# A change to a kernel

A Trainium2 kernel in Tile. Each change is traced through the code before it is run; then its result is given, and at the end why.

## The inputs

From the reference program:

~~~python
D_MODEL = 2048
BATCH = 1
SEQ = 256
DEPTH = 1
HEAD_DIM = 128
N_HEADS_A = 8
N_HEADS_B = 8
D_A = N_HEADS_A * HEAD_DIM
D_B = N_HEADS_B * HEAD_DIM
D_MIX = D_A + D_B
IDX_HEADS = 16
IDX_DIM = 64
DSA_TOPK_MAX = 256
MOBA_BLOCK = 256
MOBA_TOPK_MAX = 3
DSA_Q_CHUNK = 64
MOBA_Q_CHUNK = 16
RMS_EPS = 1e-6
NEG_INF = -1e30
COL_WIDTHS = [D_A, D_A, D_A, D_A,
              IDX_HEADS * IDX_DIM, IDX_DIM, IDX_HEADS,
              D_B, D_B, D_B, D_B]
D_IN = sum(COL_WIDTHS)
COL_SPLITS = [int(s) for s in np.cumsum(COL_WIDTHS)[:-1]]
CHUNK = 64
N_META = 16
D_ATTN = D_MODEL // 2
ATTN_HEADS = D_ATTN // HEAD_DIM
POOL_WINDOWS = (2, 4, 8, 16)
N_POOL_GROUPS = len(POOL_WINDOWS)
D_POOL = D_MODEL // 2
POOL_GROUP_DIM = D_POOL // N_POOL_GROUPS
D_FF = 11 * D_MODEL // 4
CONV_WIDTH = 3
Q_BLOCK = 128
EPS = 1e-6
SPLIT_SIZES = (D_ATTN, D_ATTN, D_ATTN, ATTN_HEADS, D_POOL, D_MODEL, D_MODEL)
SPLIT_IDX = tuple(int(i) for i in np.cumsum(SPLIT_SIZES)[:-1])
def setup_inputs(seed=0):
    out = dict(first_inputs(seed))
    for name, value in second_inputs(seed + 1).items():
        if name != "x":
            out[name + "_2"] = value
    return out
def setup_inputs(seed=0):
    import zlib
    import numpy as np
    out = dict(_drawn_inputs(seed))
    spreads = {}
    factors = {'b_ada': 5.698,
     'g_norm': 4.213,
     'q_norm_a': 8.0,
     'k_norm_a': 8.0,
     'k_norm_idx': 5.832,
     'q_norm_b': 8.0,
     'k_norm_b': 8.0,
     'mix_pre_g_2': 3.045,
     'mix_post_g_2': 13.31,
     'ffn_pre_g_2': 9.49,
     'ffn_conv_b_2': 10.053,
     'ffn_post_g_2': 20.787}
    for name, (base, spread) in spreads.items():
        noise = np.random.default_rng([zlib.crc32(name.encode()), seed]).standard_normal(out[name].shape)
        drawn = base * np.exp(spread * noise) if base else spread * noise
        out[name] = __import__('jax').numpy.asarray(drawn.astype(out[name].dtype))
    for name, factor in factors.items():
        out[name] = (out[name] * factor).astype(out[name].dtype)
    return out
~~~

## The kernel

This version passes the check below. Parts that the changes do not touch are left out, as marked.

~~~python
from contextlib import ExitStack
import numpy as np
import concourse.bass as bass
import concourse.bacc as bacc
import concourse.tile as tile
from concourse import mybir
from concourse._compat import with_exitstack
from concourse.bass_utils import run_bass_kernel_spmd
F32 = mybir.dt.float32
F32R = mybir.dt.float32r
BF16 = mybir.dt.bfloat16
AF = mybir.ActivationFunctionType
ALU = mybir.AluOpType
AX = mybir.AxisListType
PSUM = bass.MemoryType.PSUM
RAW, HI, LO, PAIRS = 8, 4, 4, 44
P = 128
D = 2048
KC = D // P
T = 256
NM = 16
TM = T + NM
Q0 = NM - 2
TQ = TM - Q0
H = 8
IH, ID = 16, 64
TOPK = 64
EPS = 1e-6
FF = 11 * D // 4
NFF = FF // P
NHALF = 2
FH = NFF // NHALF
KS = (3, 4, 4, 5)
KGROUPS = tuple((sum(KS[:j]), n) for j, n in enumerate(KS))
BIG = 1e33
NEG = -1e30
GONE = -3e38
SLOPES = [2.0 ** -(i + 1) for i in range(H)]
WINDOWS = (2, 4, 8, 16)
TMB = [("ka", 1024), ("qa", 0), ("va", 2048), ("kb", 6224), ("qb", 5200)]
C_ZA, C_QI, C_KI, C_VB, C_ZB = 3072, 4096, 5120, 7248, 8272
VEC = {}
def _vec_layout():
    at = 0
    for name, n in (("bada", 48), ("gnorm", 16), ("qna", 1), ("kna", 1), ("kni", 1), ("qnb", 1), ("knb", 1),
                    ("pre", 16), ("bq", 8), ("bk", 8), ("bv", 8), ("bf", 1), ("bu", 8), ("bga", 16), ("bgp", 16),
                    ("psc", 8), ("post", 16), ("fpre", 16), ("cw", 3 * 88), ("cb", 88)):
        VEC[name] = (at, n)
        at += n
    return at
NVEC = _vec_layout()
def pack(inp):
# ... lines 53 to 59 left out
    def fm(w):
        k, n = w.shape
        t = w.reshape(k // 1024, 8, P, n // P, P)
        return t.transpose(3, 0, 2, 1, 4).reshape(n // P, k // 1024, P, 1024)
    def tk(w):
        k, n = w.shape
        return w.reshape(k // P, P, n // 512, 512).transpose(2, 0, 1, 3)
# ... lines 67 to 88 left out
    vec = np.zeros((P, NVEC), f)
    def put(name, v):
        at, n = VEC[name]
        v = np.asarray(v)
        if v.shape[0] % P == 0:
            vec[:, at:at + n] = v.reshape(n, P).T
        else:
            vec[:v.shape[0], at] = v
    put("bada", a["b_ada"][0])
    put("gnorm", a["g_norm"][0])
    put("qna", a["q_norm_a"][0])
    put("kna", a["k_norm_a"][0])
    put("kni", np.concatenate([a["k_norm_idx"][0]] * 2))
    put("qnb", a["q_norm_b"][0])
# ... lines 103 to 115 left out
    put("cb", a["ffn_conv_b_2"][0])
    out["cT"] = a["c"][0].reshape(KC, P).T
    out["vec"] = vec
    return {k: np.ascontiguousarray(v) for k, v in out.items()}
@with_exitstack
def tile_hybrid_layers(ctx: ExitStack, tc: tile.TileContext, i: dict, out: bass.AP, dbg=None):
    nc = tc.nc
    dbg = dbg or (lambda *a: None)
    cp = ctx.enter_context(tc.tile_pool(name="const", bufs=1))
    wp = ctx.enter_context(tc.tile_pool(name="weights", bufs=1))
    up = ctx.enter_context(tc.tile_pool(name="pairs", bufs=PAIRS))
    sp = ctx.enter_context(tc.tile_pool(name="small", bufs=2))
    pm = ctx.enter_context(tc.tile_pool(name="pm", bufs=4, space=PSUM))
    pS = ctx.enter_context(tc.tile_pool(name="ps", bufs=2, space=PSUM))
    pT = ctx.enter_context(tc.tile_pool(name="pt", bufs=2, space=PSUM))
    keep = tc.keep_in_program_order
    def pair(name, shape=(P, 2, TM), dt=F32):
        return up.tile(list(shape), dt, name=name, tag="pair")
    def bank(name, f=2):
        return pair(name, (P, f, 512 // f))
    def tmp(name):
        return sp.tile([P, TM], F32, name=name, tag="tmp", bufs=4)
    def big(name):
        return sp.tile([P, 432], F32, name=name, tag="big", bufs=4)
    def ps_mm():
        return pm.tile([P, 512], F32, name="mm", tag="mm")
    def ps_s():
        return pS.tile([P, 512], F32, name="sc", tag="s")
    def ps_t():
        return pT.tile([P, 512], F32, name="tp", tag="t")
    def wraw(src, n=1024):
        r_ = wp.tile([P, 1024], F32, name="wr", tag="wr", bufs=RAW)
        d = r_[:, :n]
        if len(src.shape) == 3:
            d = d.rearrange("p (a b) -> p a b", a=src.shape[1])
        nc.sync.dma_start(d, src)
        return r_
    def wload(src, n=1024):
        r_ = wraw(src, n)
        h = wp.tile([P, 1024], F32R, name="wh", tag="wh", bufs=HI)
        lo = wp.tile([P, 1024], F32R, name="wl", tag="wl", bufs=LO)
        nc.scalar.copy(h[:, :n], r_[:, :n])
        nc.vector.tensor_tensor(lo[:, :n], r_[:, :n], h[:, :n].bitcast(F32), op=ALU.subtract)
        return h, lo
    def act_pair():
        t = pair("ap", dt=F32R)
        return t[:, 0, :], t[:, 1, :]
    def split(src, n):
        h, lo = act_pair()
        nc.scalar.copy(h[:, :n], src)
        nc.vector.tensor_tensor(lo[:, :n], src, h[:, :n].bitcast(F32), op=ALU.subtract)
        return h, lo
    def split_scaled(src, col, n):
        h, lo = act_pair()
        nc.scalar.activation(h[:, :n], src, AF.Copy, scale=col)
        nc.vector.scalar_tensor_tensor(lo[:, :n], src, col, h[:, :n].bitcast(F32), op0=ALU.mult, op1=ALU.subtract)
        return h, lo
    def mm3(ps, l, r_, start, stop):
        if len(l) == 1 or len(r_) == 1:
            nc.tensor.matmul(ps, l[-1], r_[-1], start=start, stop=stop)
            return
        nc.tensor.matmul(ps, l[0], r_[0], start=start, stop=False)
        nc.tensor.matmul(ps, l[0], r_[1], start=False, stop=False)
        nc.tensor.matmul(ps, l[1], r_[0], start=False, stop=stop)
    def cut(t, s):
        return tuple(x[:, s] for x in t)
    def fm_chunk(tiles, acts, n, first=0, m=P, off=0):
        ps = ps_mm()
        total = sum(t[1] for t in tiles)
        at = 0
        for src, nk in tiles:
            w = wload(src, nk * m)
            for j in range(nk):
                mm3(ps[:m, :n], cut(w, slice(j * m, (j + 1) * m)), cut(acts[first + at], slice(off, off + n)),
                    at == 0, at == total - 1)
                at += 1
        return ps
    def square(src, n):
        q = tmp("sq")[:, :n]
        nc.scalar.activation(q, src, AF.Square)
        return q
    def sumsq_add(ssum, src, n, first):
        if first:
            nc.scalar.activation(ssum[:, :n], src, AF.Square)
        else:
            nc.vector.tensor_tensor(ssum[:, :n], ssum[:, :n], square(src, n), op=ALU.add)
    def hold_clock(src, n):
        ps = ps_mm()
        for _ in range(n):
            nc.tensor.matmul(ps[:, :src.shape[-1]], ones, src, start=True, stop=True)
    def rsqrt_of(parts, count, n, ps=None, warm=0):
        ps = (ps_t() if ps is None else ps)[:, :n]
        for j, q in enumerate(parts):
            nc.tensor.matmul(ps, ones, q[:, :n], start=j == 0, stop=j == count - 1)
        y = sp.tile([P, TM], F32, name="rinv", tag="rinv", bufs=2)[:, :n]
        v_ = tmp("rv")[:, :n]
        t = tmp("rt")[:, :n]
        nc.scalar.activation(t, ps, AF.Ln, bias=eps, scale=1.0 / D)
        nc.scalar.activation(y, t, AF.Exp, scale=-0.5)
        nc.vector.tensor_scalar(v_, ps, 1.0 / D, EPS, op0=ALU.mult, op1=ALU.add)
        if warm:
            hold_clock(v_, warm)
        nc.vector.tensor_tensor(t, y, y, op=ALU.mult)
        nc.vector.scalar_tensor_tensor(t, t, -0.5, v_, op0=ALU.mult, op1=ALU.mult)
        nc.vector.scalar_tensor_tensor(y, t, 1.5, y, op0=ALU.add, op1=ALU.mult)
        return y
    def warm_ln():
        tc.keep_in_program_order(nc.scalar.preload_act_table_set("natural_log_exp_and_others"))
    def ssum_tile():
        return sp.tile([P, TM], F32, name="ss", tag="ss", bufs=2)
    r = cp.tile([P, KC, TM], F32, name="r")
    vec = cp.tile([P, NVEC], F32, name="vec")
    sc = cp.tile([P, 2, KC], F32, name="sc")
    nc.scalar.preload_act_table_set("exp_and_others")
    nc.sync.dma_start(sc[:, 0, :], i["cT"])
    nc.gpsimd.dma_start(vec, i["vec"])
    def v(name, j=0, n=1):
        at = VEC[name][0] + j
        return vec[:, at:at + n]
    ones = cp.tile([P, P], F32, name="ones")
    nc.vector.memset(ones, 1.0)
    eps = cp.tile([P, 1], F32, name="eps")
    nc.vector.memset(eps, EPS)
    ident = cp.tile([P, P], F32, name="ident")
    nc.gpsimd.memset(ident, 1.0)
    nc.gpsimd.affine_select(ident, ident, pattern=[[-1, P]], compare_op=ALU.is_equal, fill=0.0, base=0, channel_multiplier=1)
    ps = ps_t()
    for _ in range(8):
        nc.tensor.matmul(ps[:, :P], ones, ones, start=True, stop=True)
    nc.scalar.activation(sc[:, 1, :], sc[:, 0, :], AF.Tanh, scale=0.5)
    nc.vector.scalar_tensor_tensor(sc[:, 1, :], sc[:, 1, :], 1.0, sc[:, 0, :], op0=ALU.add, op1=ALU.mult)
    cB = cp.tile([P, 2, 1024], F32, name="cB")
    for j in range(4):
        ps = ps_mm()
        for q in range(4):
            k = 4 * j + q
            nc.tensor.matmul(ps[:, q * P:q * P + P], sc[:, 1, k:k + 1].to_broadcast([P, P]), ident, start=True, stop=True)
        nc.vector.tensor_scalar(cB[:, j // 2, (j % 2) * 512:(j % 2) * 512 + 512], ps, 0.5, None, op0=ALU.mult)
    neghalf = cp.tile([P, 16], F32, name="neghalf")
    nc.gpsimd.memset(neghalf, -0.5)
    HALF = (slice(0, 128), slice(128, 384))
    dist = pair("dist", (P, 384))
    for b, s in enumerate(HALF):
        n = s.stop - s.start
        nc.gpsimd.iota(dist[:, s], pattern=[[-1, n]], base=128 * b, channel_multiplier=1, allow_small_or_imprecise_dtypes=True)
        nc.gpsimd.affine_select(dist[:, s], dist[:, s], pattern=[[-1, n]], compare_op=ALU.is_ge, fill=BIG, base=128 * b, channel_multiplier=1)
    mod = cp.tile([P, 48], F32, name="mod")
    mpart = cp.tile([P, 48, 3], F32, name="mpart")
    qg = cp.tile([P, 2], F32, name="qg")
    nc.gpsimd.tensor_scalar(mpart[:, :, 2], v("bada", 0, 48), 0.0, None, op0=ALU.add)
    nc.gpsimd.tensor_scalar(mpart[:, 16:32, 2], mpart[:, 16:32, 2], 1.0, None, op0=ALU.add)
    nc.vector.tensor_scalar(qg[:, 0:1], v("qna"), P ** -0.5, None, op0=ALU.mult)
    nc.vector.tensor_scalar(qg[:, 1:2], v("qnb"), P ** -0.5, None, op0=ALU.mult)
    junk = [pair("junk", (P, 1024), BF16) for _ in range(2)]
    def ada(col):
        for hf in range(2):
            w = wraw(i["wada"][col, hf])
            nc.vector.tensor_tensor_reduce(junk[hf], w, cB[:, hf, :], 1.0, 0.0, op0=ALU.mult, op1=ALU.add,
                                           accum_out=mpart[:, col, hf:hf + 1])
    def mod_sum(c0, n):
        nc.vector.tensor_reduce(mod[:, c0:c0 + n], mpart[:, c0:c0 + n, :], axis=AX.X, op=ALU.add)
    hA = {}
    RINV = [None]
    def make_h(k):
        mod_sum(k, 1)
        mod_sum(16 + k, 1)
        x = tmp("xh")[:, :T]
        nc.vector.scalar_tensor_tensor(x, r[:, k, NM:], v("gnorm", k), RINV[0], op0=ALU.mult, op1=ALU.mult)
        h, lo = act_pair()
        nc.scalar.activation(h[:, :T], x, AF.Identity, scale=mod[:, 16 + k:17 + k], bias=mod[:, k:k + 1])
        nc.scalar.activation(x, x, AF.Identity, scale=mod[:, 16 + k:17 + k], bias=mod[:, k:k + 1])
        nc.vector.tensor_tensor(lo[:, :T], x, h[:, :T].bitcast(F32), op=ALU.subtract)
        hA[k] = (h, lo)
    NG = len(KGROUPS)
    acc = {}
    def acc_add(key, ps, g):
        if g == 0 or key in resident:
            acc[key] = bank("acc")
            nc.scalar.copy(acc[key].rearrange("p a b -> p (a b)"), ps)
        else:
            d = acc[key].rearrange("p a b -> p (a b)")
            nc.vector.tensor_tensor(d, ps, d, op=ALU.add)
    early = {}
    def k_tiles(src, k0, n):
        k = k0
        while k < k0 + n:
            m = min(2, k0 + n - k)
            yield [(k + j, j * 512) for j in range(m)], early.pop((id(src), k), None) or w_at(src, k, m)
            k += m
    def w_at(src, k, m):
        return wload(src[k:k + m].rearrange("a p f -> p a f"), m * 512)
    resident = {("ka", b, hf): None for b in range(2) for hf in range(2)}
    def tm_block(g, nm, b, src, k0, n):
        keys = [(nm, b, hf) for hf in range(2)]
        pss = []
        for hf, key in enumerate(keys):
            if key in resident:
                if g == 0:
                    resident[key] = ps_s() if hf == 0 else ps_t()
                pss.append(resident[key])
            else:
                pss.append(ps_mm())
        for ks, w in k_tiles(src, k0, n):
            for k, o in ks:
                for hf in range(2):
                    first = k == (0 if keys[hf] in resident else k0)
                    last = k == (KC if keys[hf] in resident else k0 + n) - 1
                    mm3(pss[hf], cut(hA[k], slice(hf * 128, hf * 128 + 128)), cut(w, slice(o, o + 512)), first, last)
        for hf, key in enumerate(keys):
            if key not in resident or g == NG - 1:
                acc_add(key, pss[hf], g)
    def fq_block(g, b, src, k0, n):
        ws = list(k_tiles(src, k0, n))
        for j in range(2):
            ps = ps_mm()
            for f in (2 * j, 2 * j + 1):
                for ks, w in ws:
                    for k, o in ks:
                        mm3(ps[:, (f % 2) * T:(f % 2) * T + T], cut(w, slice(o + f * P, o + f * P + P)), cut(hA[k], slice(0, T)),
                            k == k0, k == k0 + n - 1)
            acc_add(("qi", 2 * b + j), ps, g)
    def ki_block():
        ps = fm_chunk([(i["w1i"][0], 8), (i["w1i"][1], 8)], hA, T, m=ID + IH)
        t = tmp("ki")
        nc.scalar.copy(t[:ID + IH, :T], ps[:ID + IH, :T])
        tp = ps_mm()
        for hf in range(2):
            nc.tensor.transpose(tp[:, hf * 128:hf * 128 + ID + IH], t[:ID + IH, hf * 128:hf * 128 + 128], ident[:ID + IH, :ID + IH])
        return [tp[:, hf * 128:hf * 128 + ID + IH] for hf in range(2)]
    def merge(a, b):
        done = 0
        for n, f in enumerate(a):
            want = (n + 1) * len(b) // len(a)
            while done < want:
                b[done]()
                done += 1
            f()
    def group_steps(g):
        k0, n = KGROUPS[g]
        st = [lambda b=b: fq_block(g, b, w1q[b], k0, n) for b in range(2)]
        tm = [lambda b=b: tm_block(g, TMB[b // 2][0], b % 2, i["w1t"][b], k0, n) for b in range(10)]
        return st + tm
    def ada_steps(g):
        def last(k):
            ada(16 + k)
            make_h(k)
        k0, n = KGROUPS[g]
        return [f for k in range(k0, k0 + n) for f in (lambda k=k: ada(k), lambda k=k: last(k))]
    w1q = [i["w1q"][b] for b in range(2)]
    for j in range(4):
        nc.sync.dma_start(r[:, 4 * j:4 * j + 4, NM:], i["xT"][:, 4 * j:4 * j + 4, :])
    warm_ln()
    RINV[0] = rsqrt_of((square(r[:, k, NM:], T) for k in range(KC)), KC, T)
    st = ada_steps(0)
    for f in st[:-1]:
        f()
    early[id(w1q[0]), 0] = w_at(w1q[0], 0, 2)
    st[-1]()
    for g in range(NG - 1):
        merge(group_steps(g), ada_steps(g + 1))
        if g == 0:
            keep(nc.sync.dma_start(r[:, :, :NM], i["metaT"]))
    steps = group_steps(NG - 1)
    kiw = ki_block()
    kq = pair("kq", (P, 2, 2, ID))
    wix = sp.tile([P, 2, IH], F32, name="wix", bufs=1)
    kss = sp.tile([P, 2], F32, name="kss", bufs=1)
    krs = sp.tile([P, 2], F32, name="krs", bufs=1)
    for hf in range(2):
        sqt = tmp("sq")
        nc.scalar.activation(sqt[:, :ID], kiw[hf][:, :ID], AF.Square, accum_out=kss[:, hf:hf + 1])
        nc.scalar.activation(wix[:, hf, :], kiw[hf][:, ID:ID + IH], AF.Copy, scale=IH ** -0.5)
    nc.vector.tensor_scalar(kss, kss, 1.0 / ID, EPS, op0=ALU.mult, op1=ALU.add)
    nc.gpsimd.tensor_tensor(krs, kss, neghalf[:, :2], op=ALU.pow)
    for hf in range(2):
        for j in range(2):
            nc.vector.tensor_scalar(kq[:, hf, j, :], kiw[hf][:, :ID], krs[:, hf:hf + 1], None, op0=ALU.mult)
    kiT = pair("kiT", (P, T))
    def ki_transpose():
        tp = ps_t()
        for hf in range(2):
            nc.tensor.transpose(tp[:, hf * 128:hf * 128 + 128], kq[:, hf].rearrange("p a b -> p (a b)"), ident)
        nc.scalar.activation(kiT, tp[:, :T], AF.Copy, scale=v("kni"))
    score = pair("score", (P, 384))
    def index_head(hh):
        b = ID * (hh % 2)
        ch = hh // 2
        qt = acc["qi", ch // 2][b:b + ID, ch % 2, :]
        L = ps_s()
        nc.tensor.matmul(L[:, 0:128], qt[:, 0:128], kiT[b:b + ID, 0:128], start=True, stop=True)
        nc.tensor.matmul(L[:, 128:384], qt[:, 128:256], kiT[b:b + ID, :], start=True, stop=True)
        rl = big("rl")
        nc.scalar.activation(rl[:, :384], L[:, :384], AF.Relu, scale=ID ** -0.5)
        for hf, s in enumerate(HALF):
            w = wix[:, hf, hh:hh + 1]
            if hh == 0:
                nc.vector.tensor_scalar(score[:, s], rl[:, s], w, None, op0=ALU.mult)
            else:
                nc.vector.scalar_tensor_tensor(score[:, s], rl[:, s], w, score[:, s], op0=ALU.mult, op1=ALU.add)
    distm = pair("distm", (P, 384))
    m8 = sp.tile([P, 2, 8], F32, name="m8", bufs=1)
    def topk_start():
        for b, s in enumerate(HALF):
            nc.gpsimd.affine_select(score[:, s], score[:, s], pattern=[[-1, s.stop - s.start]], compare_op=ALU.is_ge, fill=NEG,
                                    base=128 * b, channel_multiplier=1)
    def topk_round():
        for hf, s in enumerate(HALF):
            nc.vector.max(m8[:, hf, :], score[:, s])
            nc.vector.match_replace(score[:, s], m8[:, hf, :], score[:, s], GONE)
    def topk_end():
        nc.vector.tensor_scalar(distm, score, -2e38, BIG, op0=ALU.is_gt, op1=ALU.mult)
        nc.vector.tensor_tensor(distm, distm, dist, op=ALU.add)
    heads = {}
    def head_norm(key, gain):
        nss = sp.tile([P, 16], F32, name="nss", bufs=2)
        nrs = sp.tile([P, 16], F32, name="nrs", bufs=2)
        for blk in range(2):
            for f in range(2):
                a = acc[key, blk, f].rearrange("p a b -> p (a b)")
                for h in range(4):
                    sqt = tmp("sq")
                    at = blk * 8 + f * 4 + h
                    nc.scalar.activation(sqt[:, :P], a[:, h * P:h * P + P], AF.Square, accum_out=nss[:, at:at + 1])
        nc.vector.tensor_scalar(nss, nss, 1.0 / P, EPS, op0=ALU.mult, op1=ALU.add)
        nc.gpsimd.tensor_tensor(nrs, nss, neghalf, op=ALU.pow)
        for blk in range(2):
            av = [acc[key, blk, f].rearrange("p a b -> p (a b)").rearrange("p (h d) -> p h d", h=4) for f in range(2)]
            for f in range(2):
                at = blk * 8 + f * 4
                nc.vector.tensor_tensor(av[f], av[f], nrs[:, at:at + 4, None].to_broadcast([P, 4, P]), op=ALU.mult)
            for pr in range(2):
                t = ps_t()
                for h in range(2):
                    for f in range(2):
                        nc.tensor.transpose(t[:, h * T + f * 128:h * T + f * 128 + 128], av[f][:, 2 * pr + h, :], ident)
                d = bank("hT")
                nc.scalar.activation(d.rearrange("p a b -> p (a b)"), t, AF.Copy, scale=gain)
                heads[key, 4 * blk + 2 * pr] = d[:, 0, :]
                heads[key, 4 * blk + 2 * pr + 1] = d[:, 1, :]
    gate_cols = list(range(32, 48))
    def next_gate():
        if gate_cols:
            ada(gate_cols.pop(0))
    for s_ in steps[:4]:
        s_()
    ki_transpose()
    blocks = steps[4:]
    ih = 0
    for b in range(8):
        blocks[b]()
        for _ in range(4):
            if ih < IH:
                index_head(ih)
                ih += 1
        if b < 5:
            next_gate()
        if b == 3:
            topk_start()
        if 4 <= b < 8:
            topk_round()
            topk_round()
        if b == 0:
            head_norm("ka", v("kna"))
        if b == 2:
            head_norm("qa", qg[:, 0:1])
        if b == 6:
            head_norm("kb", v("knb"))
    topk_end()
    head_norm("qb", qg[:, 1:2])
    zt = {}
    def silu2(z, src):
        n = src.shape[-1]
        t = bank("th").rearrange("p a b -> p (a b)")[:, :n]
        nc.scalar.activation(t, src, AF.Tanh, scale=0.5)
        nc.vector.scalar_tensor_tensor(z, t, 1.0, src, op0=ALU.add, op1=ALU.mult)
    def z_chunk(zi):
        ps = fm_chunk([(i["w1z"][zi, 0], 8), (i["w1z"][zi, 1], 8)], hA, T)
        if zi % 2 == 0:
            zt[zi // 2] = bank("z")
        silu2(zt[zi // 2][:, zi % 2, :], ps[:, :T])
    yA = {}
    def attn1(hh, qk, kk, vk, bias, at):
        q, k = heads[qk, hh], heads[kk, hh]
        va = [acc[vk, hh // 4, f].rearrange("p a b -> p (a b)")[:, (hh % 4) * P:(hh % 4) * P + P] for f in range(2)]
        S = ps_s()
        nc.tensor.matmul(S[:, 0:128], q[:, 0:128], k[:, 0:128], start=True, stop=True)
        nc.tensor.matmul(S[:, 128:384], q[:, 128:256], k, start=True, stop=True)
        bt = sp.tile([P, 384], F32, name="bt", tag="bt", bufs=2)
        nc.scalar.activation(bt, bias, AF.Copy, scale=-SLOPES[hh])
        ns, p = big("ns"), big("p")
        mx = sp.tile([P, 3], F32, name="mx", tag="mx", bufs=3)
        sm = sp.tile([P, 3], F32, name="sm", tag="sm", bufs=3)
        rs = sp.tile([P, 3], F32, name="rs", tag="rs", bufs=3)
        for hf, s in enumerate(HALF):
            nc.vector.tensor_tensor_reduce(ns[:, s], S[:, s], bt[:, s], -1.0, 3e38,
                                           op0=ALU.add, op1=ALU.min, accum_out=mx[:, hf:hf + 1])
        for hf, s in enumerate(HALF):
            nc.scalar.activation(p[:, s], ns[:, s], AF.Exp, scale=-1.0, bias=mx[:, hf:hf + 1], accum_out=sm[:, hf:hf + 1])
        nc.vector.reciprocal(rs[:, :2], sm[:, :2])
        for hf, s in enumerate(HALF):
            nc.vector.tensor_scalar(p[:, s], p[:, s], rs[:, hf:hf + 1], None, op0=ALU.mult)
        t = ps_t()
        for j in range(3):
            nc.tensor.transpose(t[:, j * 128:j * 128 + 128], p[:, j * 128:j * 128 + 128], ident)
        pt = big("pt")
        nc.scalar.copy(pt[:, :384], t[:, :384])
        y = ps_t()
        nc.tensor.matmul(y[:, 0:128], va[0], pt[:, 0:128], start=True, stop=True)
        nc.tensor.matmul(y[:, 128:256], va[0], pt[:, 128:256], start=True, stop=False)
        nc.tensor.matmul(y[:, 128:256], va[1], pt[:, 256:384], start=False, stop=True)
        z = zt[at // 2][:, at % 2, :]
        nc.vector.scalar_tensor_tensor(z, y[:, :T], 0.5, z, op0=ALU.mult, op1=ALU.mult)
        yA[at] = split(z, T)
    for zi in range(8):
        z_chunk(zi)
    for b in range(2):
        pss = [ps_mm() for _ in range(2)]
        for a, (ks, w) in enumerate(k_tiles(i["w1v"][b], 0, KC)):
            for k, o in ks:
                for hf in range(2):
                    mm3(pss[hf], cut(hA[k], slice(hf * 128, hf * 128 + 128)), cut(w, slice(o, o + 512)), k == 0, k == KC - 1)
            if a % 2 == 1:
                hh = b * 4 + a // 2
                attn1(hh, "qa", "ka", "va", distm, hh)
            next_gate()
        for hf in range(2):
            acc_add(("vb", b, hf), pss[hf], 0)
    for zi in range(8):
        z_chunk(8 + zi)
        next_gate()
        if zi:
            attn1(zi - 1, "qb", "kb", "vb", dist, 7 + zi)
    while gate_cols:
        next_gate()
    mod_sum(32, 16)
    rg = {}
    ss = ssum_tile()
    for part in range(2):
        for f in range(KC):
            ps = fm_chunk([(i["wout"][f, part], 8)], yA, T, first=8 * part)
            nc.vector.scalar_tensor_tensor(r[:, f, NM:], ps[:, :T], mod[:, 32 + f:33 + f], r[:, f, NM:],
                                           op0=ALU.mult, op1=ALU.add)
            if part == 0 and f == 0:
                attn1(7, "qb", "kb", "vb", dist, 15)
            if part == 1:
                rg[f] = split_scaled(r[:, f, :], v("pre", f), TM)
                if f < KC - 1:
                    sumsq_add(ss, r[:, f, :], TM, f == 0)
                if f == KC - 2:
                    warm_ln()
    dbg("r1", r)
    rinv = rsqrt_of((ss, square(r[:, KC - 1, :], TM)), 2, TM)
    mask = pair("mask", (P, 432))
    nc.gpsimd.memset(mask, 0.0)
    for s, n, base in ((0, 144, 16), (144, 272, 144), (416, 16, 14)):
        nc.gpsimd.affine_select(mask[:, s:s + n], mask[:, s:s + n], pattern=[[-1, n]], compare_op=ALU.is_ge, fill=NEG,
                                base=base, channel_multiplier=1)
    def proj(ch, n, off):
        ps = fm_chunk([(i["w2"][ch, 0], 8), (i["w2"][ch, 1], 8)], rg, n, off=off)
        t = tmp("pj")
        nc.vector.tensor_tensor(t[:, :n], ps[:, :n], rinv[:, off:off + n], op=ALU.mult)
        return t
    bqs = cp.tile([P, 8], F32, name="bqs")
    nc.vector.tensor_scalar(bqs, v("bq", 0, 8), P ** -0.5, None, op0=ALU.mult)
    fl = [pair("fl", (8, TM)) for j in range(3)]
    def forget():
# ... lines 582 to 584 left out
        nc.vector.scalar_tensor_tensor(fl[1], fl[0], -1.0, fl[0], op0=ALU.mult, op1=ALU.max)
        nc.scalar.activation(fl[2], fl[1], AF.Exp, scale=-1.0)
        nc.scalar.activation(fl[1], fl[2], AF.Ln, bias=1.0)
        nc.vector.scalar_tensor_tensor(fl[2], fl[0], 0.0, fl[1], op0=ALU.max, op1=ALU.add)
        cur, nxt, s = 2, 0, 1
        while s < TM:
            nc.vector.tensor_copy(fl[nxt][:, :s], fl[cur][:, :s])
            nc.vector.tensor_tensor(fl[nxt][:, s:], fl[cur][:, s:], fl[cur][:, :TM - s], op=ALU.add)
            cur, nxt = nxt, (1 if nxt == 0 else 0)
            s *= 2
        n2 = pair("n2", (8, 416))
        nc.vector.tensor_copy(n2[:, :144], fl[cur][:, :144])
        nc.vector.tensor_copy(n2[:, 144:], fl[cur])
        bd = pair("bd", (8, 8, 16))
        nc.vector.tensor_tensor(bd, ident[:8, :8, None].to_broadcast([8, 8, 16]), fl[cur][:, None, :16].to_broadcast([8, 8, 16]), op=ALU.mult)
        ps = ps_s()
        nc.tensor.matmul(ps[:2, :P], ones[:8, :2], bd.rearrange("p a b -> p (a b)"), start=True, stop=True)
        m2 = cp.tile([2, P], F32, name="mask2")
        nc.vector.tensor_tensor(m2.rearrange("p (a b) -> p a b", a=8), ps[:2, :P].rearrange("p (a b) -> p a b", a=8),
                                mask[:2, None, 416:432].to_broadcast([2, 8, 16]), op=ALU.add)
        n2h, n2l = (pair("n2p", (8, 416), F32R) for _ in range(2))
        nc.scalar.copy(n2h, n2)
# ... lines 607 to 609 left out
    def qkv(h):
        qk = pair("qk")
        q, k = qk[:, 0, :], qk[:, 1, :]
        t = proj(h, TQ, Q0)
        nc.scalar.activation(q[:, :TQ], t[:, :TQ], AF.Identity, scale=P ** -0.5, bias=bqs[:, h:h + 1])
        t = proj(8 + h, TM, 0)
        nc.scalar.activation(k, t, AF.Identity, bias=v("bk", h))
        t = proj(16 + h, TM, 0)
        vv = tmp("vv")
        nc.scalar.activation(vv, t, AF.Identity, bias=v("bv", h))
        tp = ps_t()
        nc.tensor.transpose(tp[:, 0:128], vv[:, 16:144], ident)
        nc.tensor.transpose(tp[:, 128:256], vv[:, 144:272], ident)
        nc.tensor.transpose(tp[:16, 256:384], vv[:, 0:16], ident)
        vt = pair("vt", (P, 384))
        nc.scalar.copy(vt[:, :256], tp[:, :256])
        nc.scalar.copy(vt[:16, 256:384], tp[:16, 256:384])
        return q, k, vt
    REGS = ((P, slice(2, 130), slice(0, 144), 144), (P, slice(130, 258), slice(144, 416), 272),
            (2, slice(0, 2), slice(416, 432), 16))
    def attn2(h, q, k, vt):
        S = ps_s()
        sel = one8[:, h:h + 1].to_broadcast([8, P])
        mx = sp.tile([P, 3], F32, name="mx", tag="mx", bufs=3)
        sm = sp.tile([P, 3], F32, name="sm", tag="sm", bufs=3)
        rs = sp.tile([P, 3], F32, name="rs", tag="rs", bufs=3)
# ... lines 636 to 640 left out
        nc.tensor.matmul(S[:2, 416:432], q[:, 0:2], k[:, :16], start=True, stop=True)
        for j, (m, qs, ks, n) in enumerate(REGS):
            b = mask[:m, ks] if j < 2 else mask2[:, 16 * h:16 * h + 16]
            nc.vector.tensor_tensor_reduce(ns[:m, ks], S[:m, ks], b, -1.0, 3e38,
                                           op0=ALU.add, op1=ALU.min, accum_out=mx[:m, j:j + 1])
        for j, (m, qs, ks, n) in enumerate(REGS):
            nc.scalar.activation(p[:m, ks], ns[:m, ks], AF.Exp, scale=-1.0, bias=mx[:m, j:j + 1], accum_out=sm[:m, j:j + 1])
        nc.vector.reciprocal(rs[:, :2], sm[:, :2])
        nc.vector.reciprocal(rs[:2, 2:3], sm[:2, 2:3])
        for j, (m, qs, ks, n) in enumerate(REGS):
            nc.vector.tensor_scalar(p[:m, ks], p[:m, ks], rs[:m, j:j + 1], None, op0=ALU.mult)
        t1 = ps_t()
        nc.tensor.transpose(t1[:, 0:128], p[:, 16:144], ident)
        nc.tensor.transpose(t1[:, 128:256], p[:, 160:288], ident)
        nc.tensor.transpose(t1[:, 256:384], p[:, 288:416], ident)
        t2 = ps_t()
        nc.tensor.transpose(t2[:16, 0:2], p[:2, 416:432], ident[:2, :2])
        nc.tensor.transpose(t2[:16, 2:130], p[:, 0:16], ident)
        nc.tensor.transpose(t2[:16, 130:258], p[:, 144:160], ident)
        q1 = big("q1")
        nc.scalar.copy(q1[:, :384], t1[:, :384])
        q2 = sp.tile([16, TQ], F32, name="q2", tag="q2", bufs=1)
# ... lines 663 to 668 left out
    one8 = cp.tile([8, 8], F32R, name="one8")
# ... lines 670 to 687 left out
        src, b, n = win[1], 0, 1
# ... lines 689 to 701 left out
    def pool_out(hf):
        w = wload(i["wpool"][hf])
        banks = [ps_s(), ps_s(), ps_t(), ps_t()]
        for g in range(2):
            for o in range(2):
                ps = banks[2 * g + o]
                for k in range(2):
                    c = (g * 2 + k) * 256 + o * P
                    mm3(ps[:, :TQ], cut(w, slice(c, c + P)), cut(dd[hf * 4 + g * 2 + k], slice(0, TQ)), k == 0, k == 1)
                j = hf * 4 + g * 2 + o
                po[j] = split_scaled(ps[:, :TQ], v("psc", j), TQ)
# ... lines 713 to 719 left out
    hb = cp.tile([P, 32], F32, name="hb")
    nc.vector.tensor_scalar(hb, v("bga", 0, 32), 0.5, None, op0=ALU.mult)
    def gate_tanh(f, j):
        t = proj(32 + 16 * j + f, TQ, Q0)
        if f % 2 == 0:
            gm[f // 2, j] = pair("gm")
        nc.scalar.activation(gm[f // 2, j][:, f % 2, :TQ], t[:, :TQ], AF.Tanh, scale=0.5, bias=hb[:, 16 * j + f:16 * j + f + 1])
    def gated(f, j, ps):
        g = gm[f // 2, j][:, f % 2, :TQ]
        nc.vector.scalar_tensor_tensor(g, g, 1.0, ps[:, :TQ], op0=ALU.add, op1=ALU.mult)
    def pooled(f):
        gated(f, 1, fm_chunk([(i["wpo"][f, 0], 8)], po, TQ))
# ... lines 732 to 753 left out
        ps = fm_chunk([(i["wo2"][f, 0], 8), (i["wo2"][f, 1], 8)], mx2, TQ)
# ... lines 755 to 763 left out
    rinv = rsqrt_of((ss, last), 2, TQ, warm=3)
    def post(k0, n):
        m, rr = mg[k0 // 2][:, k0 % 2:k0 % 2 + n, :TQ], r[:, k0:k0 + n, Q0:]
        keep(nc.vector.tensor_tensor(m, m, rinv[:, None, :].to_broadcast([P, n, TQ]), op=ALU.mult))
        keep(nc.vector.tensor_tensor(rr, m, rr, op=ALU.add))
    todo = []
    for k0, n in ((0, 1), (1, 1)) + tuple((k, 2) for k in range(2, KC, 2)):
# ... lines 771 to 779 left out
        x, col, (h, lo) = r[:, k, Q0:], v("fpre", k), rg[k]
        keep(nc.vector.scalar_tensor_tensor(lo[:, :TQ], x, col, h[:, :TQ].bitcast(F32), op0=ALU.mult, op1=ALU.subtract))
    def up_first():
        pss = [ps_s(), ps_s(), ps_t(), ps_t()]
        for a in range(8):
            w = wload(i["wup0"][a])
            for j in range(2):
                k = 2 * a + j
                for f in range(4):
                    o = j * 512 + f * P
                    mm3(pss[f][:, :TQ], cut(w, slice(o, o + P)), cut(rg[k], slice(0, TQ)), k == 0, k == KC - 1)
        return pss
    pss = up_first()
    ups = {}
    def up_chunk(j, e):
        ch = 2 * (j - 2) + e
        return fm_chunk([(i["wup"][ch, 0], 8), (i["wup"][ch, 1], 8)], rg, TQ)
# ... lines 797 to 800 left out
        last = square(r[:, KC - 1, Q0:], TQ)
# ... lines 802 to 806 left out
    def conv(ps, ch):
        a = tmp("ca")
        nc.vector.tensor_tensor(a[:, :TQ], ps[:, :TQ], rinv, op=ALU.mult)
        o = big("co")[:, :T]
        nc.scalar.activation(o, a[:, 2:TQ], AF.Identity, scale=v("cw", 2 * 88 + ch), bias=v("cb", ch))
        nc.vector.scalar_tensor_tensor(o, a[:, 1:TQ - 1], v("cw", 88 + ch), o, op0=ALU.mult, op1=ALU.add)
        nc.vector.scalar_tensor_tensor(o, a[:, 0:T], v("cw", ch), o, op0=ALU.mult, op1=ALU.add)
        return o
    def pair_out(j, og, ov):
        nc.scalar.activation(og, og, AF.Gelu_apprx_tanh)
        nc.vector.tensor_tensor(og, og, ov, op=ALU.mult)
        gg[j] = split(og, T)
# ... lines 819 to 822 left out
    gain = []
    fss = sp.tile([P, 2, 4], F32, name="fss", bufs=1)
    fms = sp.tile([P, 2], F32, name="fms", bufs=1)
    frs = sp.tile([P, 2], F32, name="frs", bufs=1)
    def order(n):
        if n == 1:
            return [(hf, 0, e) for e in range(2) for hf in range(2)]
        return [(hf, q, e) for hf in range(2) for q in range(n) for e in range(2)]
    def down_end(hf, fb, between=lambda: None):
        o = ffa[hf, fb]
        nc.vector.tensor_tensor(o, pss[hf], o, op=ALU.add)
        sq = flat(bank("sqo"))
        nc.scalar.activation(sq, o, AF.Square, accum_out=fss[:, hf, fb:fb + 1])
        between()
        nc.vector.tensor_tensor(o, o, gain[fb], op=ALU.mult)
    def residual_T(*fbs):
        for fb in fbs:
            for hf in range(2):
                t = ps_t()
                for q in range(4):
                    nc.tensor.transpose(t[:, q * P:q * P + P], r[:, 4 * fb + q, NM + hf * P:NM + hf * P + P], ident)
                rT[hf, fb] = flat(bank("rT"))
                nc.scalar.copy(rT[hf, fb], t)
    def flat(t):
        return t.rearrange("p a b -> p (a b)")
# ... lines 848 to 872 left out
    def finish(hf, fb):
        o = ffa[hf, fb]
        keep(nc.vector.scalar_tensor_tensor(o, o, frs[:, hf:hf + 1], rT[hf, fb], op0=ALU.mult, op1=ALU.add))
        (nc.sync, nc.scalar)[fb % 2].dma_start(out[hf * P:hf * P + P, fb * 512:fb * 512 + 512], o)
    def fnorm(hf):
        m = fms[:, hf:hf + 1]
        keep(nc.vector.tensor_reduce(m, fss[:, hf, :], axis=AX.X, op=ALU.add))
        keep(nc.vector.tensor_scalar(m, m, 1.0 / D, EPS, op0=ALU.mult, op1=ALU.add))
        nc.gpsimd.tensor_tensor(frs[:, hf:hf + 1], m, neghalf[:, :1], op=ALU.pow)
# ... lines 882 to 887 left out
def build(arrays, dbg=None):
    nc = bacc.Bacc("TRN2", target_bir_lowering=False, num_devices=1)
    ins = {k: nc.dram_tensor(f"in_{k}_dram", a.shape, F32, kind="ExternalInput").ap() for k, a in arrays.items()}
    out = nc.dram_tensor("out_0_dram", (T, D), F32, kind="ExternalOutput").ap()
    with tile.TileContext(nc, schedule_with_timeline_sim=True) as tc:
        tile_hybrid_layers(tc, ins, out, dbg=(lambda n, t: dbg(nc, n, t)) if dbg else None)
    return nc
def kernel(**inputs):
    arrays = pack(inputs)
    nc = build(arrays)
    res = run_bass_kernel_spmd(nc, [{f"in_{k}_dram": a for k, a in arrays.items()}], core_ids=[0])
    o = res.results[0]["out_0_dram"]
    return np.ascontiguousarray(np.asarray(o).reshape(1, T, D))
~~~

## The check

Each version is built for the chip and then run in the instruction-level simulator with its race detector on. The run must end, and the outputs must be finite and agree with the reference within bounds. A version can fail by a data race, a semaphore race, a deadlock, NaN or inf, wrong values, a read of memory that it has not written, or a refusal by the build. The simulator fills memory that was never written with NaN and refuses most reads of bytes that still belong to an earlier tile. Tile gives a tile its slot at its first write; tiles of one tag take their slots in the order in which the code first writes them, while other ready work may be reordered; a deadlock over slots is found when the kernel is built.

## Change 1, to the kernel above

~~~diff
--- before.py
+++ after.py
@@ -226,9 +226,10 @@
     r = cp.tile([P, KC, TM], F32, name="r")
     vec = cp.tile([P, NVEC], F32, name="vec")
     sc = cp.tile([P, 2, KC], F32, name="sc")
+    nc.scalar.dma_start(sc[:, 0, :], i["cT"])
     nc.scalar.preload_act_table_set("exp_and_others")
-    nc.sync.dma_start(sc[:, 0, :], i["cT"])
-    nc.gpsimd.dma_start(vec, i["vec"])
+    for j in range(4):
+        nc.sync.dma_start(r[:, 4 * j:4 * j + 4, NM:], i["xT"][:, 4 * j:4 * j + 4, :])
     def v(name, j=0, n=1):
         at = VEC[name][0] + j
         return vec[:, at:at + n]
@@ -240,7 +241,7 @@
     nc.gpsimd.memset(ident, 1.0)
     nc.gpsimd.affine_select(ident, ident, pattern=[[-1, P]], compare_op=ALU.is_equal, fill=0.0, base=0, channel_multiplier=1)
     ps = ps_t()
-    for _ in range(8):
+    for _ in range(5):
         nc.tensor.matmul(ps[:, :P], ones, ones, start=True, stop=True)
     nc.scalar.activation(sc[:, 1, :], sc[:, 0, :], AF.Tanh, scale=0.5)
     nc.vector.scalar_tensor_tensor(sc[:, 1, :], sc[:, 1, :], 1.0, sc[:, 0, :], op0=ALU.add, op1=ALU.mult)
@@ -267,9 +268,9 @@
     nc.vector.tensor_scalar(qg[:, 0:1], v("qna"), P ** -0.5, None, op0=ALU.mult)
     nc.vector.tensor_scalar(qg[:, 1:2], v("qnb"), P ** -0.5, None, op0=ALU.mult)
     junk = [pair("junk", (P, 1024), BF16) for _ in range(2)]
-    def ada(col):
+    def ada(col, ws=None):
         for hf in range(2):
-            w = wraw(i["wada"][col, hf])
+            w = ws.pop(0) if ws else wraw(i["wada"][col, hf])
             nc.vector.tensor_tensor_reduce(junk[hf], w, cB[:, hf, :], 1.0, 0.0, op0=ALU.mult, op1=ALU.add,
                                            accum_out=mpart[:, col, hf:hf + 1])
     def mod_sum(c0, n):
@@ -277,10 +278,9 @@
     hA = {}
     RINV = [None]
     def make_h(k):
-        mod_sum(k, 1)
-        mod_sum(16 + k, 1)
         x = tmp("xh")[:, :T]
         nc.vector.scalar_tensor_tensor(x, r[:, k, NM:], v("gnorm", k), RINV[0], op0=ALU.mult, op1=ALU.mult)
+        nc.vector.tensor_reduce(mod[:, k:k + 17:16], mpart[:, k:k + 17:16, :], axis=AX.X, op=ALU.add)
         h, lo = act_pair()
         nc.scalar.activation(h[:, :T], x, AF.Identity, scale=mod[:, 16 + k:17 + k], bias=mod[:, k:k + 1])
         nc.scalar.activation(x, x, AF.Identity, scale=mod[:, 16 + k:17 + k], bias=mod[:, k:k + 1])
@@ -295,12 +295,11 @@
         else:
             d = acc[key].rearrange("p a b -> p (a b)")
             nc.vector.tensor_tensor(d, ps, d, op=ALU.add)
-    early = {}
     def k_tiles(src, k0, n):
         k = k0
         while k < k0 + n:
             m = min(2, k0 + n - k)
-            yield [(k + j, j * 512) for j in range(m)], early.pop((id(src), k), None) or w_at(src, k, m)
+            yield [(k + j, j * 512) for j in range(m)], w_at(src, k, m)
             k += m
     def w_at(src, k, m):
         return wload(src[k:k + m].rearrange("a p f -> p a f"), m * 512)
@@ -324,6 +323,42 @@
         for hf, key in enumerate(keys):
             if key not in resident or g == NG - 1:
                 acc_add(key, pss[hf], g)
+    def quad(g, k0, n):
+        pss = {}
+        tiles = {}
+        out = []
+        def begin():
+            for b in range(4):
+                for hf in range(2):
+                    key = (TMB[b // 2][0], b % 2, hf)
+                    if key in resident:
+                        if g == 0:
+                            resident[key] = ps_s() if hf == 0 else ps_t()
+                        pss[key] = resident[key]
+                    else:
+                        pss[key] = ps_mm()
+        def load(k):
+            m = min(2, k0 + n - k)
+            for b in range(4):
+                w = w_at(i["w1t"][b], k, m)
+                for j in range(m):
+                    tiles[b, k + j] = w, j * 512
+        def step(k):
+            if k == k0:
+                begin()
+            if (k - k0) % 2 == 0 and (0, k) not in tiles:
+                load(k)
+            for b in range(4):
+                w, o = tiles.pop((b, k))
+                for hf in range(2):
+                    key = (TMB[b // 2][0], b % 2, hf)
+                    mm3(pss[key], cut(hA[k], slice(hf * 128, hf * 128 + 128)), cut(w, slice(o, o + 512)),
+                        k == (0 if key in resident else k0), k == (KC if key in resident else k0 + n) - 1)
+            if k == k0 + n - 1:
+                for key, ps in pss.items():
+                    if key not in resident or g == NG - 1:
+                        acc_add(key, ps, g)
+        return [(1.38 * 4, k, lambda k=k: step(k)) for k in range(k0, k0 + n)], load
     def fq_block(g, b, src, k0, n):
         ws = list(k_tiles(src, k0, n))
         for j in range(2):
@@ -342,40 +377,88 @@
         for hf in range(2):
             nc.tensor.transpose(tp[:, hf * 128:hf * 128 + ID + IH], t[:ID + IH, hf * 128:hf * 128 + 128], ident[:ID + IH, :ID + IH])
         return [tp[:, hf * 128:hf * 128 + ID + IH] for hf in range(2)]
-    def merge(a, b):
-        done = 0
-        for n, f in enumerate(a):
-            want = (n + 1) * len(b) // len(a)
-            while done < want:
-                b[done]()
-                done += 1
-            f()
     def group_steps(g):
         k0, n = KGROUPS[g]
-        st = [lambda b=b: fq_block(g, b, w1q[b], k0, n) for b in range(2)]
-        tm = [lambda b=b: tm_block(g, TMB[b // 2][0], b % 2, i["w1t"][b], k0, n) for b in range(10)]
-        return st + tm
-    def ada_steps(g):
-        def last(k):
+        st, load = quad(g, k0, n)
+        st += [(1.38 * n, k0 + n - 1, lambda b=b: fq_block(g, b, w1q[b], k0, n)) for b in range(2)]
+        st += [(1.38 * n, k0 + n - 1, lambda b=b: tm_block(g, TMB[b // 2][0], b % 2, i["w1t"][b], k0, n)) for b in range(4, 10)]
+        return st, load
+    def ada_steps(k):
+        def last():
             ada(16 + k)
             make_h(k)
-        k0, n = KGROUPS[g]
-        return [f for k in range(k0, k0 + n) for f in (lambda k=k: ada(k), lambda k=k: last(k))]
+        return [lambda: ada(k), last]
+    def run(steps, ahead, at):
+        for cost, k, f in steps:
+            while ahead and (ahead[0][0] < at + cost or ahead[0][1] <= k):
+                ahead.pop(0)[2]()
+            f()
+            at += cost
+        return at
     w1q = [i["w1q"][b] for b in range(2)]
-    for j in range(4):
-        nc.sync.dma_start(r[:, 4 * j:4 * j + 4, NM:], i["xT"][:, 4 * j:4 * j + 4, :])
     warm_ln()
-    RINV[0] = rsqrt_of((square(r[:, k, NM:], T) for k in range(KC)), KC, T)
-    st = ada_steps(0)
-    for f in st[:-1]:
-        f()
-    early[id(w1q[0]), 0] = w_at(w1q[0], 0, 2)
-    st[-1]()
+    sqs = []
+    for j in range(8):
+        q = bank("sq")
+        nc.scalar.activation(q, r[:, 2 * j:2 * j + 2, NM:], AF.Square)
+        if j >= 4 and j % 2 == 1:
+            nc.vector.tensor_tensor(sqs[-1], sqs[-1], q, op=ALU.add)
+        else:
+            sqs.append(q)
+    w00 = [wraw(i["wada"][c, hf]) for c in (0, 16) for hf in range(2)]
+    nc.sync.dma_start(vec, i["vec"])
+    nsum = [q[:, j, :] for q in sqs for j in range(2)]
+    RINV[0] = rsqrt_of(nsum, len(nsum), T)
+    for c in (0, 16):
+        ada(c, w00)
+    make_h(0)
+    groups = [group_steps(g) for g in range(NG)]
+    groups[0][1](0)
+    ahead = []
+    t = 0
     for g in range(NG - 1):
-        merge(group_steps(g), ada_steps(g + 1))
+        k0, n = KGROUPS[g + 1]
+        length = 16.6 * KGROUPS[g][1]
+        a = (5.5 * KGROUPS[g][1] if g == 0 else 5.5 * (KGROUPS[g][1] - 1))
+        z = length + 5.5 * (n - 1) - 9
+        ahead += [(t + a + (z - a) * (j + e / 2) / (n - 0.5), k0 + j, f) for j in range(n) for e, f in enumerate(ada_steps(k0 + j))]
+        t += length
+    ahead = [(0, k, f) for k in range(1, KS[0]) for f in ada_steps(k)] + ahead
+    at = 0
+    for g in range(NG - 1):
+        at = run(groups[g][0], ahead, at)
         if g == 0:
             keep(nc.sync.dma_start(r[:, :, :NM], i["metaT"]))
-    steps = group_steps(NG - 1)
+    heads = {}
+    def head_norm(key, gain):
+        nss = sp.tile([P, 16], F32, name="nss", bufs=2)
+        nrs = sp.tile([P, 16], F32, name="nrs", bufs=2)
+        for blk in range(2):
+            for f in range(2):
+                a = acc[key, blk, f].rearrange("p a b -> p (a b)")
+                for h in range(4):
+                    sqt = tmp("sq")
+                    at = blk * 8 + f * 4 + h
+                    nc.scalar.activation(sqt[:, :P], a[:, h * P:h * P + P], AF.Square, accum_out=nss[:, at:at + 1])
+        nc.vector.tensor_scalar(nss, nss, 1.0 / P, EPS, op0=ALU.mult, op1=ALU.add)
+        nc.gpsimd.tensor_tensor(nrs, nss, neghalf, op=ALU.pow)
+        for blk in range(2):
+            av = [acc[key, blk, f].rearrange("p a b -> p (a b)").rearrange("p (h d) -> p h d", h=4) for f in range(2)]
+            for f in range(2):
+                at = blk * 8 + f * 4
+                nc.vector.tensor_tensor(av[f], av[f], nrs[:, at:at + 4, None].to_broadcast([P, 4, P]), op=ALU.mult)
+            for pr in range(2):
+                t = ps_t()
+                for h in range(2):
+                    for f in range(2):
+                        nc.tensor.transpose(t[:, h * T + f * 128:h * T + f * 128 + 128], av[f][:, 2 * pr + h, :], ident)
+                d = bank("hT")
+                nc.scalar.activation(d.rearrange("p a b -> p (a b)"), t, AF.Copy, scale=gain)
+                heads[key, 4 * blk + 2 * pr] = d[:, 0, :]
+                heads[key, 4 * blk + 2 * pr + 1] = d[:, 1, :]
+    at = run(groups[NG - 1][0][:KS[-1]], ahead, at)
+    steps = [f for _, _, f in groups[NG - 1][0][KS[-1]:]]
+    head_norm("ka", v("kna"))
     kiw = ki_block()
     kq = pair("kq", (P, 2, 2, ID))
     wix = sp.tile([P, 2, IH], F32, name="wix", bufs=1)
@@ -425,43 +508,16 @@
     def topk_end():
         nc.vector.tensor_scalar(distm, score, -2e38, BIG, op0=ALU.is_gt, op1=ALU.mult)
         nc.vector.tensor_tensor(distm, distm, dist, op=ALU.add)
-    heads = {}
-    def head_norm(key, gain):
-        nss = sp.tile([P, 16], F32, name="nss", bufs=2)
-        nrs = sp.tile([P, 16], F32, name="nrs", bufs=2)
-        for blk in range(2):
-            for f in range(2):
-                a = acc[key, blk, f].rearrange("p a b -> p (a b)")
-                for h in range(4):
-                    sqt = tmp("sq")
-                    at = blk * 8 + f * 4 + h
-                    nc.scalar.activation(sqt[:, :P], a[:, h * P:h * P + P], AF.Square, accum_out=nss[:, at:at + 1])
-        nc.vector.tensor_scalar(nss, nss, 1.0 / P, EPS, op0=ALU.mult, op1=ALU.add)
-        nc.gpsimd.tensor_tensor(nrs, nss, neghalf, op=ALU.pow)
-        for blk in range(2):
-            av = [acc[key, blk, f].rearrange("p a b -> p (a b)").rearrange("p (h d) -> p h d", h=4) for f in range(2)]
-            for f in range(2):
-                at = blk * 8 + f * 4
-                nc.vector.tensor_tensor(av[f], av[f], nrs[:, at:at + 4, None].to_broadcast([P, 4, P]), op=ALU.mult)
-            for pr in range(2):
-                t = ps_t()
-                for h in range(2):
-                    for f in range(2):
-                        nc.tensor.transpose(t[:, h * T + f * 128:h * T + f * 128 + 128], av[f][:, 2 * pr + h, :], ident)
-                d = bank("hT")
-                nc.scalar.activation(d.rearrange("p a b -> p (a b)"), t, AF.Copy, scale=gain)
-                heads[key, 4 * blk + 2 * pr] = d[:, 0, :]
-                heads[key, 4 * blk + 2 * pr + 1] = d[:, 1, :]
     gate_cols = list(range(32, 48))
     def next_gate():
         if gate_cols:
             ada(gate_cols.pop(0))
-    for s_ in steps[:4]:
+    for s_ in steps[:2]:
         s_()
     ki_transpose()
-    blocks = steps[4:]
+    blocks = steps[2:]
     ih = 0
-    for b in range(8):
+    for b in range(6):
         blocks[b]()
         for _ in range(4):
             if ih < IH:
@@ -471,16 +527,13 @@
             next_gate()
         if b == 3:
             topk_start()
-        if 4 <= b < 8:
+        if b >= 4:
             topk_round()
             topk_round()
-        if b == 0:
-            head_norm("ka", v("kna"))
-        if b == 2:
+        if b == 1:
             head_norm("qa", qg[:, 0:1])
-        if b == 6:
+        if b == 4:
             head_norm("kb", v("knb"))
-    topk_end()
     head_norm("qb", qg[:, 1:2])
     zt = {}
     def silu2(z, src):
@@ -528,6 +581,9 @@
         yA[at] = split(z, T)
     for zi in range(8):
         z_chunk(zi)
+        if zi < TOPK // 8 - 4:
+            topk_round()
+    topk_end()
     for b in range(2):
         pss = [ps_mm() for _ in range(2)]
         for a, (ks, w) in enumerate(k_tiles(i["w1v"][b], 0, KC)):
~~~

### Trace

1. The hunks in order.
- Top of the kernel: `cT` now loads on the scalar queue. Four `xT` loads into `r` move up. `nc.gpsimd.dma_start(vec, i["vec"])` is removed.
- Warm-up matmuls: 8 become 5, in one `t` bank.
- `ada` takes an optional list of loaded `wr` tiles.
- `make_h`: two `mod_sum` calls become one strided reduce over `mpart` and `mod`.
- `early` is removed from `k_tiles`.
- `quad` is new: eight PSUM banks (`mm`, `s`, `t`) and four `wh`/`wl` tiles at a time.
- `merge` is replaced by `run`. Squares go through `pair` tiles, `w00` takes four `wr` slots, and `nc.sync.dma_start(vec, i["vec"])` now stands after `w00`.
- `head_norm` moves up. The block loop runs 6 trips instead of 8, and four top-k rounds move into the `z_chunk` loop.

2. `sc` and `r`. The writer `nc.scalar.dma_start(sc[:, 0, :], i["cT"])` precedes the Tanh that reads `sc[:, 0, :]`. The `xT` loads write columns `NM:` of `r` before the squares read them. The Trainium skill page on DMA lists SP and ACT as issuers of plain loads, so both queues are legal. Five warm-up matmuls write only a bank whose result is not used. These close.

3. `vec`: who writes it before the first read? `v(name)` returns a slice of `vec`. The lines between the second and third hunks are unchanged, and they include
`nc.gpsimd.tensor_scalar(mpart[:, :, 2], v("bada", 0, 48), 0.0, None, op0=ALU.add)`.
The context of the third hunk keeps `nc.vector.tensor_scalar(qg[:, 0:1], v("qna"), P ** -0.5, ...)` and its `qnb` twin. All three read `vec`: columns 0 to 47 for `bada`, column 64 for `qna`, and column 67 for `qnb` (48 + 16 = 64, then qna, kna, kni, qnb).

4. Could some other line have written those columns by then? The only write of `vec` in the old code was the removed gpsimd load. The only write in the new code is `nc.sync.dma_start(vec, i["vec"])`, after the eight squares and after `w00`, well below `mpart`, `qg`, `junk` and every function definition. `v` itself only slices. The top-level statements before the reads write `r`, `sc`, `ones`, `eps`, `ident`, `cB`, `neghalf`, `dist` and the PSUM tiles `ps`, none of them `vec`.

5. Could scheduling carry the load ahead of the reads? Dependencies are recorded as the instructions are traced. A read traced before a write becomes a write-after-read: the load must follow the three reads, not precede them. Moving the load earlier would break that edge. The load being on a different queue does not help either, because the generated waits hold the load behind the readers. So on every schedule the readers see `vec` without data. Moreover `vec` is given its slot at its first write, so at these reads it has no written slot at all.

6. What would the data be? Never-written memory holds NaN, so `mpart[:, :, 2]` and `qg` would carry NaN into `mod` and the head gains. The read itself is met before that spread, since the check fails a read of memory that was not written.

7. The remaining places. `make_h`: `mod[:, k:k + 17:16]` selects columns k and k+16, two elements, and `mpart[:, k:k + 17:16, :]` gives [P, 2, 3] reduced over the last axis. For k = 15 the last column is 31, inside 48. Both feeding `ada` calls come before `make_h(k)`. This closes.

8. `w00` holds the four tiles for columns 0 and 16 in two halves. `ada(0, w00)` pops two and `ada(16, w00)` pops two. Four of the eight `wr` slots are used. This closes.

9. The squares: j = 0..3 append, j = 4 appends, j = 5 adds into it, j = 6 appends, j = 7 adds. Six banks give twelve slices, and `rsqrt_of` gets `len(nsum)` = 12, so `start` and `stop` fall on the first and last. This closes.

10. `quad` banks. `ka` is resident, with 2 `s` and 2 `t` banks. `qa` takes 4 `mm` banks, which equals the pool's 4. At group 0, `rsqrt_of`'s `t` bank is read before `resident` takes its second one. While `ka` is resident, `fq_block` and `tm_block` draw only `mm` banks, after `acc_add` for `qa`. Each bank has one group, so a `first_mm` clear hits no neighbour, which is the hazard the Trainium skill's PSUM page describes. `head_norm("ka")` uses `t` banks only after the last group's `acc_add`. This closes.

11. `quad` weights. `load(k)` takes 4 of the 4 `wh` slots. With k0 = 0, n = 3, the preload covers k = 0 and 1; step 2 loads one more column per block after the old tiles were popped. For n = 5, loads fall at offsets 0, 2 and 4, the last with m = 1. No other `wload` comes between the preload and step 0, because `ada` uses only `wr`. This closes.

12. `run` issues pending `ada` work while `ahead[0][1] <= k`, so `make_h(k)` precedes step k. At group 0, the entries for k = 1 and 2 have time 0 and go before step 0. The last group's first five steps drain what is left. This closes.

13. Block loop: the last group has 4 quads' worth of blocks done, then 2 `fq` and 6 `tm` steps. `steps[2:]` has 6 entries. Sixteen index heads finish at b = 3, where `topk_start` runs. Rounds: 2 at b = 4, 2 at b = 5, and 4 in `z_chunk` (`TOPK // 8 - 4` = 4), so 8 in all, then `topk_end` before `attn1` reads `distm`. `kb` blocks are entries 2 and 3, before b = 4. This closes.

14. Weighing: the new schedule's banks, slots and counts hold up. The single fault is the late load of `vec`, whose three earlier readers stand in unchanged lines. It is certain on every schedule and comes near the start. NaN on the way would be its consequence, and a build-time complaint about the unplaced tile would be the same fault seen earlier. The forecast is a read of memory that has not been written.

Verdict before the run: it reads memory that it has not written, or goes out of bounds (chance of passing: 4 in 100).

### Result

The version read memory that it had not written, or went out of bounds.

~~~text
RuntimeError: Attempt to read data for sbuf tensor vec_77 (id: 7) accessed memory that's uninitialized
~~~

## Trying a fix

Step 3 found this fault: `vec_77` is the tile `vec`, and its `bada`, `qna` and `qnb` readers precede its only load. The readers must come after that load, so they move below it, still ahead of `ada` and `make_h`; the load keeps its place behind `w00`.

~~~diff
--- before.py
+++ after.py
@@ -264,8 +264,4 @@
     mpart = cp.tile([P, 48, 3], F32, name="mpart")
     qg = cp.tile([P, 2], F32, name="qg")
-    nc.gpsimd.tensor_scalar(mpart[:, :, 2], v("bada", 0, 48), 0.0, None, op0=ALU.add)
-    nc.gpsimd.tensor_scalar(mpart[:, 16:32, 2], mpart[:, 16:32, 2], 1.0, None, op0=ALU.add)
-    nc.vector.tensor_scalar(qg[:, 0:1], v("qna"), P ** -0.5, None, op0=ALU.mult)
-    nc.vector.tensor_scalar(qg[:, 1:2], v("qnb"), P ** -0.5, None, op0=ALU.mult)
     junk = [pair("junk", (P, 1024), BF16) for _ in range(2)]
     def ada(col, ws=None):
@@ -408,4 +404,8 @@
     w00 = [wraw(i["wada"][c, hf]) for c in (0, 16) for hf in range(2)]
     nc.sync.dma_start(vec, i["vec"])
+    nc.gpsimd.tensor_scalar(mpart[:, :, 2], v("bada", 0, 48), 0.0, None, op0=ALU.add)
+    nc.gpsimd.tensor_scalar(mpart[:, 16:32, 2], mpart[:, 16:32, 2], 1.0, None, op0=ALU.add)
+    nc.vector.tensor_scalar(qg[:, 0:1], v("qna"), P ** -0.5, None, op0=ALU.mult)
+    nc.vector.tensor_scalar(qg[:, 1:2], v("qnb"), P ** -0.5, None, op0=ALU.mult)
     nsum = [q[:, j, :] for q in sqs for j in range(2)]
     RINV[0] = rsqrt_of(nsum, len(nsum), T)
~~~

Each reader of `vec` is now traced after the load and waits for it, while `mpart[:, :, 2]` is written before the first `make_h` reduces it and `qg` before any `head_norm`. No tile is added. The remaining risk is a second fault that the early stop hid: the 44 `pair` slots are tight around `score`, `kiT`, the earlier `head_norm` and the late `distm`. Transposes and score matmuls that free such slots need no new one, so a pass is likely. Chance of passing: 82 in 100.

The patched version passed the check.

The pass confirms that the order of load and readers was the fault and that the rest of change 1 holds in the check; the patched version was not run on a chip. The patch cures it: the readers need the data, so no surplus order is added. The load stays behind `w00`. It gives up nothing that change 1 had, because `mpart[:, :, 2]` and `qg` could never be formed rightly before that load. The two moved pairs were not tested alone.

## Why change 1 failed

Tile takes dependencies from the traced order, so a load traced after its readers must follow them, and a read traced before the only write gets no data from it. That comes from Tile's dependency tracking together with the code. In the starting kernel the early load on the gpsimd queue, above `def v`, protected these lines.

A chip would be harmed too (not run): the readers would take whatever SBUF held, and `mpart` and `qg` would never receive the biases and gains.

The trace in hindsight. The forecast was right, and by the real cause: steps 3 to 5 decided it, and they hold on the point that decides. The columns recount correctly: `bada` 0 to 47, `qna` 64, `qnb` 67.

Step 4 is false in one phrase, "every function definition": `head_norm`, `index_head`, `z_chunk` and `attn1` are all defined below the new load. The finding does not need it, since the load does stand below `mpart`, `qg` and `junk`. Step 13's "4 quads' worth of blocks" is miscounted: there is one `quad` of four blocks, run in five steps. Its count of the 2 `fq` and 6 `tm` steps that follow is right. Step 10's "Each bank has one group" holds for the eight banks of `quad` but not for the `fq_block` banks named beside them: each of those takes two groups, in its two halves. The second group starts only after the first has ended, so its clear of the written-bits does no harm.

The result settles step 14's doubt about "a build-time complaint about the unplaced tile": the run reported an uninitialized read instead. The patched version keeps the `quad` schedule, the moved `head_norm` and the late top-k rounds, so the closings of steps 7 to 13 stand as far as the check can tell. The trace counted no `pair` slots; the pass shows that the 44 suffice.

To carry over. When a change moves a load later in a Tile kernel, list every instruction traced between the old place and the new one that reads the tile, including reads through a helper such as `v(...)` in unchanged lines that the diff does not print.
